# Two hybrid layers, then sparse and differential attention layers with MLPs

A Trainium2 kernel in Tile, and a series of changes to it. Each change is traced through the code, then its result is given.

The kernel first records its operations in a `Plan`, which derives dependencies from the elements each operation reads and writes, assigns slots, fixes an order for the Tensor, Vector, Scalar and Sync queues, and emits it; the framework supplies the semaphores. Weights arrive in `raw` tiles and are split into `hi` and `lo` parts, so that three matmuls into a PSUM bank stand for one product of higher precision. Two `first_layer` passes are followed by a sparse-attention layer and a differential-attention layer, each with a projection, an MLP and layer norms. The modulation vectors of these layers come from small units queued in `pending`, which `background` records between weight loads and `need` records by force. `quiet[0]` holds back the unforced ones.

## The inputs

The reference program's inputs, by name, type and shape:

~~~text
x: float32 [1, 256, 1024]
positions: int32 [1, 256]
norm_w: float32 [2, 1024]
w_in: float32 [2, 1024, 5376]
attn_sinks: float32 [2, 8]
hgrn_norm_w: float32 [2, 128]
w_up_attn: float32 [2, 512, 1024]
w_up_hgrn: float32 [2, 512, 1024]
w_out: float32 [2, 1024, 1024]
lb_logits: float32 [2, 512]
final_norm_w: float32 [1024]
c_2: float32 [1, 1024]
rel_bias_2: float32 [32, 16]
ada_w_2: float32 [2, 1024, 6144]
ada_b_2: float32 [2, 6144]
ln_g_2: float32 [2, 2, 1024]
ln_b_2: float32 [2, 2, 1024]
a_w_in_2: float32 [1, 1024, 1864]
a_kv_norm_2: float32 [1, 256]
a_w_uk_2: float32 [1, 16, 64, 256]
a_w_uv_2: float32 [1, 16, 256, 64]
a_w_o_2: float32 [1, 1024, 1024]
b_w_in_2: float32 [1, 1024, 3072]
b_lambda_2: float32 [1, 4, 64]
b_subln_2: float32 [1, 128]
b_w_o_2: float32 [1, 1024, 1024]
mlp_w1_2: float32 [2, 1024, 4096]
mlp_w2_2: float32 [2, 4096, 1024]
~~~

## The kernel

This version passes the check below. Parts that the changes do not touch are left out, as marked.

~~~python
import bisect
import math
from contextlib import ExitStack
import numpy as np
import concourse.bass as bass
import concourse.tile as tile
from concourse import mybir
from concourse._compat import with_exitstack
F32 = mybir.dt.float32
F32R = mybir.dt.float32r
I32 = mybir.dt.int32
AF = mybir.ActivationFunctionType
ALU = mybir.AluOpType
AX = mybir.AxisListType
P = 128
T = 256
D = 1024
KD = D // P
DEPTH = 2
NEG = -1e30
HOLD = 130.0
GAP = 10000.0
HOLDERS = ("V", "S")
LEAD = 300
ADA0, ADA1, ADA2 = 0, 1, (1, 1, 1, 1, 1)
QUIET = (True, False, False, True)
CYCLIC = ("raw", "hi", "lo")
SLOTS = {"raw": 3, "hi": 5, "lo": 5, "s4": 20, "tmp": 4, "s2": 9, "s1": 5, "s16": 48, "bankA": 4, "bankB": 4}
TAKEN = -3e38
DN_ALPHA = (2 * DEPTH) ** 0.25
LAM_INIT = 0.8 - 0.6 * math.exp(-0.3 * 1)
LEVELS = (1, 2, 4, 8, 16, 32, 64)
C_ID = 0
C_WIN = C_ID + P
C_TRI = C_WIN + P
C_TREE = C_TRI + P
C_RST = C_TREE + 64 * len(LEVELS)
C_FREQ = C_RST + 64
C_HOT = C_FREQ + 8
C_ONE = C_HOT + 384
C_END = C_ONE + 1
# ... lines 42 to 63 left out
class XT:
    def __init__(self, hi, lo):
        self.parts = hi, lo
    def at(self, part, k, s):
        t = self.parts[part]
        per = t[0].shape[1]
        return t[k // per][:, k % per, s]
    def blk(self, part, k0, n, s):
        t = self.parts[part]
        per = t[0].shape[1]
        return t[k0 // per][:, k0 % per:k0 % per + n, s]
# ... lines 75 to 88 left out
    def __init__(self, root, parts, idx, steps):
        self.root, self.parts, self.idx, self.steps = root, parts, idx, steps
    @property
    def shape(self):
        return (self.parts[1] - self.parts[0],) + self.idx.shape
    def __getitem__(self, key):
        if not isinstance(key, tuple):
            key = (key,)
        p, rest = key[0], key[1:]
        a, b, _ = p.indices(self.parts[1] - self.parts[0])
        parts = (self.parts[0] + a, self.parts[0] + b)
        return View(self.root, parts, self.idx[rest] if rest else self.idx, self.steps + (("get", key),))
    def bitcast(self, dt):
        return View(self.root, self.parts, self.idx, self.steps + (("bitcast", dt),))
    def to_broadcast(self, shape):
        return View(self.root, self.parts, np.broadcast_to(self.idx, tuple(shape[1:])),
                    self.steps + (("to_broadcast", shape),))
    def rearrange(self, pattern, **sizes):
        left, right = (side.replace("(", " ( ").replace(")", " ) ").split()[1:] for side in pattern.split("->"))
        groups, cur, names = [], None, []
        for tok in left:
            if tok == "(":
                cur = []
            elif tok == ")":
                groups.append(cur)
                cur = None
            elif cur is not None:
                cur.append(tok)
            else:
                groups.append([tok])
        dims = []
        for g, size in zip(groups, self.idx.shape, strict=True):
            known = 1
            for n in g:
                known *= sizes.get(n, 1)
            for n in g:
                dims.append(sizes.get(n, size // known))
                names.append(n)
        out = self.idx.reshape(dims)
        order, merged, cur = [], [], None
        for tok in right:
            if tok == "(":
                cur = []
            elif tok == ")":
                merged.append(cur)
                cur = None
            else:
                order.append(names.index(tok))
                if cur is not None:
                    cur.append(tok)
                else:
                    merged.append([tok])
        out = out.transpose(order)
        size = dict(zip(names, dims))
        shape = []
        for g in merged:
            n = 1
            for t in g:
                n *= size[t]
            shape.append(n)
        return View(self.root, self.parts, out.reshape(shape), self.steps + (("rearrange", (pattern, sizes)),))
# ... lines 150 to 161 left out
    def mask(self):
        flat = np.unique(self.idx)
        a, b = int(flat[0]), int(flat[-1]) + 1
        return (a, b, None if b - a == flat.size else flat)
def overlap(x, y):
# ... lines 167 to 171 left out
    if m[2] is None:
        return bool(((n[2] >= m[0]) & (n[2] < m[1])).any())
    if n[2] is None:
        return bool(((m[2] >= n[0]) & (m[2] < n[1])).any())
    return bool(np.intersect1d(m[2], n[2], assume_unique=True).size)
def covers(x, y):
    (p, m), (q, n) = x, y
    if p[0] > q[0] or p[1] < q[1] or m[0] > n[0] or m[1] < n[1]:
        return False
    if m[2] is None:
        return True
    if n[2] is None:
        return False
    return m[2].size >= n[2].size and bool(np.isin(n[2], m[2], assume_unique=True).all())
class Op:
    __slots__ = ("eng", "call", "args", "kw", "cost", "prio", "preds", "succs", "tiles", "n", "left", "ready", "start", "end",
                 "table", "kind", "begin", "anchor", "due", "late")
WAIT = {("S", "S"): 153.0, ("S", "V"): 142.0, ("S", "PE"): 271.0, ("S", "SP"): 80.0,
        ("V", "S"): 128.0, ("V", "V"): 127.0, ("V", "PE"): 256.0, ("V", "SP"): 80.0,
        ("PE", "S"): 197.0, ("PE", "V"): 196.0, ("PE", "PE"): 0.0, ("PE", "SP"): 140.0,
        ("SP", "S"): 908.0, ("SP", "V"): 908.0, ("SP", "PE"): 978.0, ("SP", "SP"): 908.0}
class Plan:
    WINDOW, COLUMNS = 3413.333, 3060.0
    def __init__(self, slots):
        self.ops = []
        self.tiles = []
        self.slots = slots
        self.anchor = True
        self.names = {}
    def tile(self, cls, shape, dtype, name):
        n = self.names[name] = self.names.get(name, -1) + 1
        t = Logical(self, cls, shape, dtype, f"{name}_{n}")
        self.tiles.append(t)
        return t.view
    def op(self, eng, call, args, kw, outs, ins, cost, table=None, kind=""):
        o = Op()
        o.eng, o.call, o.args, o.kw, o.cost, o.table, o.kind = eng, call, args, kw, cost, table, kind
        o.n = len(self.ops)
        o.anchor = self.anchor
        o.preds, o.succs, o.tiles = set(), [], []
        for views, write in ((ins, False), (outs, True)):
            for v in views:
                t = v.root
                if t not in o.tiles:
                    o.tiles.append(t)
                    t.users.append(o)
                key = ((0, 128), (0, 1 << 30, None)) if t.whole else (v.parts, v.mask())
                keep = []
                for rec in t.seen:
                    q, w, k = rec
                    if q is o:
                        keep.append(rec)
                        continue
                    hit = (write or w or (t.whole and q.eng != eng)) and overlap(key, k)
                    if hit:
                        o.preds.add(q)
                    if not (write and hit and covers(key, k)):
                        keep.append(rec)
                keep.append((o, write, key))
                t.seen = keep
        for q in o.preds:
            q.succs.append(o)
        self.ops.append(o)
        return o
    def after(self, o, q):
        if q is not None and q is not o and q not in o.preds:
            o.preds.add(q)
            q.succs.append(o)
# ... lines 240 to 261 left out
    def schedule(self, engines, table_cost=1283.0, hwdge=450.0, dma_first=1150.0):
        WINDOW, COLUMNS = self.WINDOW, self.COLUMNS
        self.deadlines(CYCLIC)
        passed = {}
        full = [False, 0]
        def pe_end(s, cost, cols):
            per = cols / cost
            while cost > 1e-6:
# ... lines 270 to 395 left out
    def emit(self, make):
        for o in self.order:
            for t in o.tiles:
                if t.real is None:
                    t.real = make(t)
            res = lambda v: v.resolve() if isinstance(v, View) else v
            o.call(*[res(v) for v in o.args], **{k: res(v) for k, v in o.kw.items()})
class Recorder:
    def __init__(self, plan, eng, real, cost):
        self._p, self._e, self._r, self._c = plan, eng, real, cost
    def __getattr__(self, name):
        def record(*args, **kw):
            views = [v for v in args if isinstance(v, View)] + [v for v in kw.values() if isinstance(v, View)]
            outs = [args[0]] if isinstance(args[0], View) else []
# ... lines 410 to 420 left out
TABLES = {AF.Exp: "exp", AF.Sigmoid: "sigmoid", AF.Ln: "ln", AF.Sin: "sin"}
def free_size(v):
    n = 1
    for s in v.shape[1:]:
        n *= s
    return n
def cost_vector(name, args, kw):
    n = free_size(args[0])
    psum = any(isinstance(v, View) and v.root.whole for v in args)
# ... lines 430 to 445 left out
    return c, None, ""
def cost_scalar(name, args, kw):
    n = free_size(args[0])
    c = (51 if args[1].root.whole else 94) + n / 1.2
    c += 93 * ("accum_out" in kw) + 93 * sum(isinstance(kw.get(k), View) for k in ("scale", "bias"))
    return c, TABLES.get(args[2]), ""
def cost_tensor(name, args, kw):
    if name == "transpose":
        return 107.0, 256.0, "pe"
    n = free_size(args[2])
    share = args[1].shape[0] / 128.0
    if args[1].root.dtype == F32R:
        return 2 + max(n, 256) / 2.4, n * share, "pe"
    return 4 + max(4 * n, 512) / 2.4, 4 * n * share, "pe"
def cost_dma(name, args, kw):
    v = args[0] if isinstance(args[0], View) else args[1]
    run = min(x.shape[-1] for x in args if hasattr(x, "shape"))
    return free_size(v) * 4 * v.shape[0] / 360.0 * (2 if run < 128 else 1), None, "dma"
def raw_view(v, fn):
    return View(v.root, v.parts, v.idx, v.steps + (("raw", fn),))
def rows(ap, off, n, parts=P):
    return bass.AP(tensor=ap.tensor, offset=ap.offset + off, ap=[[0, parts], [1, n]])
def record(nc, plan, a, out, dbg):
    slots = plan.slots
    V = Recorder(plan, "V", nc.vector, cost_vector)
    S = Recorder(plan, "S", nc.scalar, cost_scalar)
    PE = Recorder(plan, "PE", nc.tensor, cost_tensor)
    SP = Recorder(plan, "SP", nc.sync, cost_dma)
    def fixed(shape, dt, name):
        cls = "fixed_" + name
        slots[cls] = 1
        return plan.tile(cls, shape, dt, name)
    def dram(shape, name):
        cls = "dram"
        slots[cls] = slots.get(cls, 0) + 1
        return plan.tile(cls, shape, F32, name)
    def big(name, dt=F32):
        return plan.tile("s4", [P, 1024], dt, name)
    def tmpE(name):
        return plan.tile("tmp", [P, 1024], F32, name)
    tmpW = tmpE
    def half(name, dt=F32):
        return plan.tile("s2", [P, 512], dt, name)
    def small(name, n=16, dt=F32):
        return plan.tile("s16" if n <= 16 else "s1", [P, n], dt, name)
    def bankA(name):
        return plan.tile("bankA", [P, 512], F32, name)
    def bankB(name):
        return plan.tile("bankB", [P, 512], F32, name)
    def tt(o, x, y, op):
        return V.tensor_tensor(o, x, y, op=op)
    def stt(o, x, s, y, op0, op1, **kw):
        return V.scalar_tensor_tensor(o, x, s, y, op0=op0, op1=op1, **kw)
    def ts(o, x, s1, s2_, op0, op1=None):
        if op1 is None:
            return V.tensor_scalar(o, x, s1, None, op0=op0)
        return V.tensor_scalar(o, x, s1, s2_, op0=op0, op1=op1)
    def act(o, x, f, **kw):
        return S.activation(o, x, f, **kw)
    def later_load(dst, src):
        q = plan.ops[max(0, len(plan.ops) - 1 - LEAD)]
        plan.after(SP.dma_start(dst, src), q)
    def mm(o, l, r, first, last=False):
        return PE.matmul(o, l, r, start=first, stop=last, skip_group_check=True)
    def dump(name, ap):
        if name in dbg:
            SP.dma_start(dbg[name], ap)
    MUL, ADD, SUB, MAX, MIN = ALU.mult, ALU.add, ALU.subtract, ALU.max, ALU.min
# ... lines 514 to 519 left out
    def wunit(src, k, n, name):
        raw = plan.tile("raw", [P, 2048], F32, "raw")
        rv = raw[:, :k * n].rearrange("p (k n) -> p k n", k=k)
        SP.dma_start(rv, src)
        return split(rv, k, n, name)
    def split(rv, k, n, name):
        per = 1024 // n
        outs = []
        for k0 in range(0, k, per):
            kk = min(per, k - k0)
            hi = plan.tile("hi", [P, 1024], F32R, "whi")
            lo = plan.tile("lo", [P, 1024], F32R, "wlo")
# ... lines 532 to 534 left out
            tt(l, rv[:, k0:k0 + kk], h.bitcast(F32), SUB)
            outs += [(h[:, j], l[:, j]) for j in range(kk)]
        return outs
    def wcols(w, nk, c0, n, name):
        wv = w.rearrange("(k p) n -> p k n", p=P)
        per = max(1, 2048 // n)
        res = []
        for k0 in range(0, nk, per):
            kk = min(per, nk - k0)
            res += wunit(wv[:, k0:k0 + kk, c0:c0 + n], kk, n, name)
            background(1)
        return res
    def mm3_tok(o, xT, k, tb, w, first, last):
        s = slice(tb * P, tb * P + P)
        mm(o, xT.at(0, k, s), w[0], first)
        mm(o, xT.at(0, k, s), w[1], False)
        mm(o, xT.at(1, k, s), w[0], False, last)
    def mm3_feat(o, wh, wl, xT, k, s, first, last):
        mm(o, wh, xT.at(0, k, s), first)
        mm(o, wh, xT.at(1, k, s), False)
        mm(o, wl, xT.at(0, k, s), False, last)
    def gemm_tok(xT, ws, n, evac):
        nk = len(ws)
        for tb in range(2):
            o = bankA("gt")
            for k in range(nk):
                mm3_tok(o[:, :n], xT, k, tb, ws[k], k == 0, k == nk - 1)
            evac(tb, o[:, :n])
    def gemm_feat(xT, ws, n, evac):
        nk = len(ws)
        for c in range(0, n // P, 2):
            o = bankA("gf").rearrange("p (c t) -> p c t", c=2)
            for cc in range(2):
                cs = slice((c + cc) * P, (c + cc + 1) * P)
                for k in range(nk):
                    mm3_feat(o[:, cc], ws[k][0][:, cs], ws[k][1][:, cs], xT, k, slice(0, T),
                             cc == 0 and k == 0, False)
            evac(c // 2, o)
    def gemm_out(w, xT, evac):
        acc = [[bankA("go") for _ in range(2)] for _ in range(2)]
        for kh in range(2):
            ws = [wunit(w.rearrange("(k p) n -> p k n", p=P)[:, 4 * kh:4 * kh + 4, 512 * ch:512 * ch + 512], 4, 512,
                        "wo") for ch in range(2)]
            background(2)
            for i in range(4):
                tb, ch = (i % 2, i // 2) if kh == 0 else (i // 2, i % 2)
                for k in range(4):
                    mm3_tok(acc[tb][ch], xT, 4 * kh + k, tb, ws[ch][k], kh == 0 and k == 0, kh == 1 and k == 3)
        for tb in range(2):
            evac(tb, acc[tb])
    def new_xT(name, nk=8):
        return XT(*([big(f"{name}{w}{i}", F32R).rearrange("p (k t) -> p k t", k=4) for i in range(nk // 4)]
                    for w in "hl"))
    def new_xT4(name):
        return new_xT(name, 4)
    def to_xT(src, xT, k0, tb, n=4, dst=None):
        o = bankB("tr").rearrange("p (k t) -> p k t", k=4)
        for j in range(n):
            PE.transpose(o[:, j], src[:, j * P:(j + 1) * P], ident)
        s = slice(tb * P, tb * P + P)
        put_xT(o[:, :n], xT, k0, n, s)
    def to_xT_affine(src, xT, k0, tb, A, B=None):
        o = bankB("tr").rearrange("p (k t) -> p k t", k=4)
        for j in range(4):
            PE.transpose(o[:, j], src[:, j * P:(j + 1) * P], ident)
        s = slice(tb * P, tb * P + P)
        hi, lo = (xT.blk(w, k0, 4, s) for w in (0, 1))
        f = half("aff").rearrange("p (k t) -> p k t", k=4)
        for j in range(4):
            sc = A[:, k0 + j:k0 + j + 1]
            sh = None if B is None else B[:, k0 + j:k0 + j + 1]
            if k0 == 0:
                if B is None:
                    ts(f[:, j], o[:, j], sc, None, MUL)
                else:
                    ts(f[:, j], o[:, j], sc, sh, MUL, ADD)
            elif B is None:
                act(f[:, j], o[:, j], AF.Copy, scale=sc)
            else:
                act(f[:, j], o[:, j], AF.Identity, scale=sc, bias=sh)
        act(hi, f, AF.Copy)
        tt(lo, f, hi.bitcast(F32), SUB)
    def put_xT(src, xT, k0, n, s):
        hi = xT.blk(0, k0, n, s)
        act(hi, src, AF.Copy)
        tt(xT.blk(1, k0, n, s), src, hi.bitcast(F32), SUB)
    def rsqrt(dst, ssq, n, scale, eps):
        v = small("rv", 8)[:, :n]
        y = small("ry", 8)[:, :n]
        t = small("rt", 8)[:, :n]
        b = small("rb", 8, I32)[:, :n]
        s26 = 2.0 ** 26
        ts(v, ssq, scale * s26, eps * s26, MUL, ADD)
        ts(b, v.bitcast(I32), 1, None, ALU.logical_shift_right)
        ts(y.bitcast(I32), b, -1.0, float(0xDF3759DF - 2 ** 32), MUL, ADD)
        for i, c in enumerate((3.0, 12.0, 768.0)):
            if n == 1:
                stt(t, y, v, y, MUL, MUL)
            else:
                tt(t, y, y, MUL)
                tt(t, t, v, MUL)
            stt(dst if i == 2 else y, t, c, y, SUB, MUL)
    pending = []
    quiet = [False]
    derived = set()
    def background(n, force=False):
        for _ in range(n):
            if pending and (force or not quiet[0]):
                go = pending.pop(0)
                if go is not None:
                    go()
    def need(what):
        while what not in derived:
            background(1, True)
    xsrc = a["x"].rearrange("o (b p) d -> p (o b) d", p=P)
    SP.dma_start(x[:, 0], xsrc[:, 0])
    SP.dma_start(cst, a["consts"])
    SP.dma_start(x[:, 1], xsrc[:, 1])
    vec1, vec2 = half("vec1")[:, :P], half("vec2")[:, :P]
    VG, VB, VF, VC, VL, VN = 0, 32, 64, 72, 80, 88
    V.memset(vec1, 0.0)
    V.memset(vec2, 0.0)
    for r0, name, n in ((VG, "ln_g_2", 32), (VB, "ln_b_2", 32), (VF, "final_norm_w", 8), (VC, "c_2", 8),
                        (VL, "lb_logits", 8), (VN, "norm_w", 16)):
        s = a[name]
        SP.dma_start(vec1[r0:r0 + n], bass.AP(tensor=s.tensor, offset=s.offset, ap=[[P, n], [1, P]]))
    s = a["ada_b_2"]
    SP.dma_start(vec2[:96], bass.AP(tensor=s.tensor, offset=s.offset, ap=[[P, 96], [1, P]]))
    pos_i = fixed([P, 2], I32, "pos_i")
    SP.dma_start(pos_i, a["positions"].rearrange("o (b p) -> p (o b)", p=P))
# ... lines 665 to 691 left out
    CC = fixed([P, 2, 16], F32, "CC")
    SS = fixed([P, 2, 16], F32, "SS")
# ... lines 694 to 699 left out
    MAGIC = 1.5 * 2.0 ** 23
# ... lines 701 to 722 left out
    SH_T, SC_T, G_T, SH_C, SC_C, G_C = range(6)
    def ada_split(l, sp):
        accs = {}
        def unit(u):
            def go():
                raw = plan.tile("raw", [P, 2048], F32, "raw")
                rv = raw.rearrange("p (k n) -> p k n", k=2)
                wv = a["ada_w_2"][l].rearrange("(k p) n -> p k n", p=P)
                SP.dma_start(rv, wv[:, 2 * u:2 * u + 2, sp * D:(sp + 1) * D])
                if u == 0:
                    accs["a"] = big("acc")
                acc = accs["a"]
                for k in range(2):
                    kk = 2 * u + k
                    if kk == 0:
                        ts(acc, rv[:, k], sc_col[:, 0:1], None, MUL)
                    else:
                        stt(acc, rv[:, k], sc_col[:, kk:kk + 1], acc, MUL, ADD)
                if u == 3:
                    o = bankB("ad")
                    plan.anchor = False
                    for j in range(8):
                        PE.matmul(o[:, j:j + 1], acc[:, j * P:(j + 1) * P], one, start=j == 0, stop=True,
                                  skip_group_check=True)
                    plan.anchor = True
                    tt(modc[l][:, sp], o[:, :8], col2[:, l * 48 + sp * 8:l * 48 + sp * 8 + 8], ADD)
            return go
        return [unit(u) for u in range(4)]
    grow_d = [[dram([8, P], f"grow{l}{i}") for i in range(2)] for l in range(DEPTH)]
    affA = [fixed([P, 2, 8], F32, f"affA{l}") for l in range(DEPTH)]
    affB = [fixed([P, 2, 8], F32, f"affB{l}") for l in range(DEPTH)]
    def derive_aff(l, i):
        c = modc[l]
        sc, sh = (SC_T, SH_T) if i == 0 else (SC_C, SH_C)
        def go():
            derived.add(("aff", l, i))
            if i == 0 and l == 0:
                stt(affA[l][:, i], c[:, sc], 1.0, col1[:, VF:VF + 8], ADD, MUL)
                V.tensor_copy(affB[l][:, i], c[:, sh])
                return
            n = 16 * l + 8 * i - 8 if i == 0 else 16 * l
            stt(affA[l][:, i], c[:, sc], 1.0, col1[:, VG + n:VG + n + 8], ADD, MUL)
            stt(affB[l][:, i], c[:, sc], 1.0, col1[:, VB + n:VB + n + 8], ADD, MUL)
            tt(affB[l][:, i], affB[l][:, i], c[:, sh], ADD)
        return go
    def derive_g(l, i):
        def go():
            derived.add(("g", l, i))
            d = small("gp1", 8)
            ts(d, modc[l][:, G_T if i == 0 else G_C], 1.0, None, ADD)
            o = bankB("dr")
            plan.anchor = False
            PE.transpose(o[:8, :P], d, ident)
            plan.anchor = True
            r = small("drow", P)
            V.tensor_copy(r[:8], o[:8, :P])
            SP.dma_start(grow_d[l][i], r[:8])
        return go
    def g_row(l, i):
        need(("g", l, i))
        t = big("grow")
        later_load(t, raw_view(grow_d[l][i], lambda ap: bass.AP(tensor=ap.tensor, offset=ap.offset, ap=[[0, P], [1, D]])))
        return t
    def in_row(ap, off, name, n=D):
        t = big(name)
        later_load(t[:, :n], rows(ap, off, n))
        return t
    def ada(l, sps, then, spacing):
        us = [u for sp in sps for u in ada_split(l, sp)]
        for u in us:
            pending.extend([None] * spacing + [u])
        pending.extend(then)
    pending.extend([None] * ADA0)
    ada(0, (SC_T, SH_T), [derive_aff(0, 0)], ADA1)
    ada(0, (G_T,), [derive_g(0, 0)], ADA1)
    ada(0, (SC_C, SH_C), [derive_aff(0, 1)], ADA1)
    def softmax_group(banks, biases, nh, nk, den, nm, name, sink=None, pre=None):
        mx = small("mx")
        ps = []
        for j in range(2):
            s = half("sc" + name)
            sv = s[:, :nh * nk].rearrange("p (h k) -> p h k", h=nh)
            bv = banks[j][:, :nh * nk].rearrange("p (h k) -> p h k", h=nh)
# ... lines 806 to 809 left out
        n = 2 * nh
        if sink is None:
            ts(nm[:, :n], mx[:, :n], -1.0, None, MUL)
        else:
# ... lines 814 to 835 left out
    def normed(tb):
        ssq = small("ssq", 8)
        h = tmpE("h")
        act(h, x[:, tb], AF.Square, accum_out=ssq[:, :1])
        rs = small("rs", 8)
        rsqrt(rs[:, :1], ssq[:, :1], 1, 1.0 / D, 1e-6)
        ts(h, x[:, tb], rs[:, :1], None, MUL)
        return h, rs
    def silu_tok(ws, xT, name):
        t = big(name)
        def evac(tb, o):
            d = t[:, tb * 512:(tb + 1) * 512]
            act(d, o, AF.Sigmoid)
            tt(d, d, o, MUL)
        gemm_tok(xT, ws, 512, evac)
        return t
    def first_layer(l):
# ... lines 853 to 856 left out
        for tb in range(2):
            h, _ = normed(tb)
            for q in range(2):
                to_xT_affine(h[:, q * 512:(q + 1) * 512], xT, 4 * q, tb, col1[:, VN + 8 * l:VN + 8 * l + 8])
        vh = big("vh")
        def evac_v(tb, o):
            act(vh[:, tb * 512:(tb + 1) * 512], o, AF.Copy)
        gemm_tok(xT, wcols(w, KD, 2304, 512, "i"), 512, evac_v)
        quiet[0] = True
        kin, lf, qin = big("kin"), tmpW("lf"), big("qin")
        v4 = lambda t: t.rearrange("p (h t) -> p h t", h=4)
        def evac_f(c, o):
            d = slice(2 * c, 2 * c + 2)
            act(v4(lf)[:, d], o, AF.Sigmoid)
            act(v4(kin)[:, d], o, AF.Sigmoid, scale=-1.0)
            for h in range(2 * c, 2 * c + 2):
                ts(v4(lf)[:, h], v4(lf)[:, h], oml[:, l, h:h + 1], lb[:, l, h:h + 1], MUL, ADD)
                ts(v4(kin)[:, h], v4(kin)[:, h], oml[:, l, h:h + 1], None, MUL)
        gemm_feat(xT, wcols(w, KD, 1792, 512, "f"), 512, evac_f)
        def evac_q(c, o):
            d = slice(2 * c, 2 * c + 2)
            act(v4(qin)[:, d], o, AF.Sigmoid)
            tt(v4(qin)[:, d], v4(qin)[:, d], o, MUL)
        gemm_feat(xT, wcols(w, KD, 1280, 512, "q"), 512, evac_q)
        tiny = tmpE("tiny")
        BIG = 2.0 ** 80
# ... lines 883 to 894 left out
        AT = big("AT")
# ... lines 896 to 903 left out
        def pairs(t, m_):
            return t.rearrange("p (n two m) -> p n two m", two=2, m=m_)
        for li, m_ in enumerate(LEVELS):
            E = tmpE("E")
            W = tmpW("W")
# ... lines 909 to 930 left out
        E = tmpE("E")
        W = tmpW("W")
# ... lines 933 to 947 left out
        AX_ = half("AX")
# ... lines 949 to 979 left out
        def evac_aq(tb, o):
            act(qkv[tb][:, :512], o, AF.Copy, scale=0.125)
        gemm_tok(xT, wq, 512, evac_aq)
        def evac_kv(tb, o):
            act(qkv[tb][:, 512:768], o, AF.Copy)
# ... lines 985 to 1010 left out
        for tb in range(2):
# ... lines 1012 to 1016 left out
            for p0, p1 in groups:
# ... lines 1018 to 1033 left out
                for c in range(2 * nh):
                    h = 2 * p0 + c
                    for kb in range(nk // P):
                        mm(o_ps[:, h * 64:(h + 1) * 64], pT[c, kb],
                           qkv[kb][:, 640 + 64 * (h // 4):704 + 64 * (h // 4)], firsto, kb == nk // P - 1)
                        firsto = False
            ao = half("ao")
            tt(ao.rearrange("p (h d) -> p h d", d=64), o_ps.rearrange("p (h d) -> p h d", d=64),
               rden[:, :, None].to_broadcast([P, 8, 64]), MUL)
            tt(ao, ao, zz[:, tb * 512:(tb + 1) * 512], MUL)
            dump(f"a{l}{tb}", ao)
            to_xT(ao, aT, 0, tb)
        quiet[0] = False
        mT = new_xT("mT")
        for ch in range(2):
            gates = []
            for gi, c0 in ((0, 3328), (1, 4352)):
                gt = big(f"gate{gi}").rearrange("p (c t) -> p c t", c=4)
                def evac_g(c, o):
                    act(gt[:, 2 * c:2 * c + 2], o, AF.Copy)
                gemm_feat(xT, wcols(w, KD, c0 + 512 * ch, 512, "gate"), 512, evac_g)
                act(gt, gt, AF.Sigmoid)
# ... lines 1056 to 1074 left out
        def evac_o(tb, banks):
            for ch in range(2):
                xs = x[:, tb, 512 * ch:512 * ch + 512]
                tt(xs, xs, banks[ch], ADD)
        gemm_out(a["w_out"][l], mT, evac_o)
        dump(f"x{l}", x)
    def relative_bias():
        o = bankB("rb")
        q = plan.ops[-1]
        plan.after(PE.matmul(o[:16, :384], relx[:33], cst[:33, C_HOT:C_HOT + 384], start=True, stop=True), q)
        grow = half("grow")[:16, :384]
        V.tensor_copy(grow, o[:16, :384])
        skew = dram([16, P, 384], "skew")
        SP.dma_start(skew, grow[:, None, :].to_broadcast([16, P, 384]))
        return skew
    for l in range(DEPTH):
        first_layer(l)
        if l == 0:
            skew = relative_bias()
        if dbg.get("stop") == f"first{l}":
            return
    quiet[0] = False
    need(("aff", 0, 0))
    tbias = [big(f"tbias{g}").rearrange("p (h k) -> p h k", h=4) for g in range(4)]
    for g in range(4):
        off = 4 * g * P * 384 + P - 1
        later_load(tbias[g], raw_view(skew, lambda ap, off=off: bass.AP(
            tensor=ap.tensor, offset=ap.offset + off, ap=[[383, P], [P * 384, 4], [1, 256]])))
    fw = in_row(a["final_norm_w"], 0, "fw")
    xT = new_xT("hT")
    for tb in range(2):
        h, rs = normed(tb)
        for q in range(2):
            to_xT_affine(h[:, q * 512:(q + 1) * 512], xT, 4 * q, tb, affA[0][:, 0], affB[0][:, 0])
        tt(x[:, tb], h, fw, MUL)
    dump("xf", x)
    def layer_norm(tb, banks, g1, gr, br, xT, A, B):
        t, h = tmpW("lnt"), tmpE("lnh")
        sm = small("lsm")
        col = lambda i: sm[:, i:i + 1]
        halves = [slice(0, 512), slice(512, 1024)]
        for q, s in enumerate(halves):
            tt(t[:, s], banks[q], g1[:, s], MUL)
            stt(t[:, s], x[:, tb, s], DN_ALPHA, t[:, s], MUL, ADD, accum_out=col(q))
            if q == 0:
                ts(col(2), col(0), -2.0 / D, None, MUL)
            act(h[:, s], t[:, s], AF.Square, bias=col(2), accum_out=col(3 + q))
        tt(col(5), col(0), col(1), ADD)
        stt(col(7), col(5), -1.0 / D, col(2), MUL, SUB)
        stt(col(8), col(7), -1.0, col(7), MUL, MUL)
        ts(col(6), col(5), -1.0 / D, None, MUL)
        tt(col(9), col(3), col(4), ADD)
        stt(col(10), col(9), 1.0 / D, col(8), MUL, ADD)
        rs = small("rs", 8)
        rsqrt(rs[:, :1], col(10), 1, 1.0, 1e-5)
        if xT is None:
            for s in halves:
                stt(t[:, s], t[:, s], col(6), gr[:, s], ADD, MUL)
                stt(x[:, tb, s], t[:, s], rs[:, :1], br[:, s], MUL, ADD)
                SP.dma_start(out.rearrange("o (b p) d -> p (o b) d", p=P)[:, tb, s], x[:, tb, s])
            return
        for q, s in enumerate(halves):
            if q == 0:
                ts(t[:, s], t[:, s], col(6), rs[:, :1], ADD, MUL)
            else:
                tt(col(11), col(6), rs[:, :1], MUL)
                act(t[:, s], t[:, s], AF.Identity, scale=rs[:, :1], bias=col(11))
            to_xT_affine(t[:, s], xT, 4 * q, tb, A, B)
        tt(t, t, gr, MUL)
        tt(x[:, tb], t, br, ADD)
    def out_proj(w, mT, l, xT):
        quiet[0] = QUIET[1 + 2 * l]
        need(("aff", l, 1))
        g1 = g_row(l, 0)
        gr, br = in_row(a["ln_g_2"], (2 * l) * D, "lng"), in_row(a["ln_b_2"], (2 * l) * D, "lnb")
        gemm_out(w, mT, lambda tb, banks: layer_norm(tb, banks, g1, gr, br, xT, affA[l][:, 1], affB[l][:, 1]))
    def mlp(l, xT, xT_next):
        quiet[0] = False
        last = l == DEPTH - 1
        acc = [[bankA("dn") for _ in range(2)] for _ in range(2)]
        w2v = a["mlp_w2_2"][l].rearrange("(k p) n -> p k n", p=P)
        for f in range(8):
            w1 = wcols(a["mlp_w1_2"][l], KD, 512 * f, 512, "w1")
            uT = new_xT4("uT")
            if f < 2:
                for tb in range(2):
                    o = bankB("uo")
                    for k in range(KD):
                        mm3_tok(o, xT, k, tb, w1[k], k == 0, k == KD - 1)
                    r = half("ur")
                    act(r, o, AF.Relu)
                    act(r, r, AF.Square)
                    to_xT(r, uT, 0, tb)
            else:
                for c in range(2):
                    o = bankB("uo").rearrange("p (c t) -> p c t", c=2)
                    for cc in range(2):
                        cs = slice((2 * c + cc) * P, (2 * c + cc + 1) * P)
                        for k in range(KD):
                            mm3_feat(o[:, cc], w1[k][0][:, cs], w1[k][1][:, cs], xT, k, slice(0, T),
                                     cc == 0 and k == 0, False)
                    r = half("ur").rearrange("p (c t) -> p c t", c=2)
                    act(r, o, AF.Relu)
                    act(r, r, AF.Square)
                    hi, lo = (uT.blk(w_, 2 * c, 2, slice(0, T)) for w_ in (0, 1))
                    V.tensor_copy(hi, r)
                    tt(lo, r, hi.bitcast(F32), SUB)
            w2 = []
            for k in range(0, 4, 2):
                w2 += wunit(w2v[:, 4 * f + k:4 * f + k + 2], 2, 1024, "w2")
                background(1)
            for tb in range(2):
                for ch in range(2):
                    for k in range(4):
                        cs = slice(512 * ch, 512 * ch + 512)
                        mm3_tok(acc[tb][ch], uT, k, tb, (w2[k][0][:, cs], w2[k][1][:, cs]),
                                f == 0 and k == 0, f == 7 and k == 3)
        if not last:
            need(("aff", l + 1, 0))
        g1 = g_row(l, 1)
        gr, br = in_row(a["ln_g_2"], (2 * l + 1) * D, "lng"), in_row(a["ln_b_2"], (2 * l + 1) * D, "lnb")
        A, B = (None, None) if last else (affA[l + 1][:, 0], affB[l + 1][:, 0])
        for tb in range(2):
            layer_norm(tb, acc[tb], g1, gr, br, xT_next, A, B)
    def dsa(xT, mT):
        quiet[0] = QUIET[0]
        w = a["a_w_in_2"][0]
        wv = w.rearrange("(k p) n -> p k n", p=P)
        kvn = in_row(a["a_kv_norm_2"], 0, "kvn", 256)
        cT = XT(*([half("cT" + w_, F32R).rearrange("p (k t) -> p k t", k=2)] for w_ in "hl"))
        ikT = half("ikT")[:, :T]
        iw = [small("iw", 8) for _ in range(2)]
        iscale = 8 ** -0.5 * 64 ** -0.5
        def evac_c(tb, o):
            ssq, rs = small("ssq", 8), small("rs", 8)
            ck = half("ck")
            ik = small("ik", P)
            act(ck[:, 256:], o[:, :256], AF.Square, accum_out=ssq[:, :1])
            act(ik.rearrange("p (e d) -> p e d", e=2), o[:, None, 256:320].to_broadcast([P, 2, 64]), AF.Copy)
            rsqrt(rs[:, :1], ssq[:, :1], 1, 1.0 / 256, 1e-5)
            stt(ck[:, :256], o[:, :256], rs[:, :1], kvn[:, :256], MUL, MUL)
            ts(iw[tb], o[:, 320:328], iscale, None, MUL)
            o2 = bankB("tc")
# ... lines 1218 to 1221 left out
        for k0 in (0, 4):
            raw = plan.tile("raw", [P, 2048], F32, "raw")
# ... lines 1224 to 1230 left out
        def evac_iq(tb, o):
            iq = half("iq")
            act(iq, o, AF.Copy)
            o2 = bankB("ti")
            for i in range(4):
                PE.transpose(o2[:, i * P:(i + 1) * P], iq[:, i * P:(i + 1) * P], ident)
            act(iqT[:, :, tb * P:(tb + 1) * P], o2.rearrange("p (i t) -> p i t", i=4), AF.Copy)
# ... lines 1238 to 1278 left out
        raw = plan.tile("raw", [P, 2048], F32, "raw")
        ukr = raw.rearrange("p (i r) -> p i r", i=8)
        SP.dma_start(ukr, uk)
        for q in range(2):
            wt = []
            for rc in range(2):
# ... lines 1285 to 1287 left out
                hi = plan.tile("hi", [P, 1024], F32R, "whi")[:, :512]
                lo = plan.tile("lo", [P, 1024], F32R, "wlo")[:, :512]
# ... lines 1290 to 1292 left out
            def evac_k(c, o):
                act(kT[q][:, 2 * c:2 * c + 2], o, AF.Copy)
# ... lines 1295 to 1297 left out
        raw = plan.tile("raw", [P, 2048], F32, "raw")
# ... lines 1299 to 1304 left out
            def evac_vv(tb, o):
                act(vt[tb][:, cs], o, AF.Copy)
# ... lines 1307 to 1309 left out
        for hg in range(2):
            def evac_q(c, o):
                act(qT[hg][:, 2 * c:2 * c + 2], o, AF.Copy, scale=0.125)
            gemm_feat(xT, wcols(w, KD, 512 * hg, 512, "dq"), 512, evac_q)
            for tb in range(2):
# ... lines 1315 to 1319 left out
                for p0 in range(0, 4, nh):
# ... lines 1321 to 1338 left out
                    for c in range(2 * nh):
                        h = 2 * p0 + c
                        hv = 8 * hg + h
                        for kb in range(nk // P):
                            mm(o_ps[:, h * 64:(h + 1) * 64], pT[c, kb], vt[kb][:, hv * 64:(hv + 1) * 64],
                               firsto, kb == nk // P - 1)
                            firsto = False
                ao = half("ao")
                tt(ao.rearrange("p (h d) -> p h d", d=64), o_ps.rearrange("p (h d) -> p h d", d=64),
                   rden[:, :, None].to_broadcast([P, 8, 64]), MUL)
                dump(f"dsa{tb}{hg}", ao)
                to_xT(ao, mT, 4 * hg, tb)
    def diff(xT, mT):
        quiet[0] = QUIET[2]
        w = a["b_w_in_2"][0]
        lr = small("lr", 256)
        later_load(lr, rows(a["b_lambda_2"], 0, 256))
        pr = small("lp", 256)
        l4 = lr.rearrange("p (m two d) -> p m two d", two=2, d=64)
        prv = pr[:, :P].rearrange("p (m d) -> p m d", d=64)
# ... lines 1359 to 1362 left out
        lam = small("lam", 8)
        tt(lam[:, :1], ls[:, 2:3], ls[:, 3:4], SUB)
        ts(lam[:, :1], lam[:, :1], LAM_INIT, None, ADD)
        sub = small("sub", P)
# ... lines 1367 to 1375 left out
            def evac_vv(tb, o):
                act(vt[tb][:, cs], o, AF.Copy)
            gemm_tok(xT, wcols(w, KD, 2048 + 512 * ch, 512, "bv"), 512, evac_vv)
        for hg in range(2):
            def evac_q(c, o):
                act(qT[hg][:, 2 * c:2 * c + 2], o, AF.Copy, scale=0.125)
            def evac_k(c, o):
                act(kT[hg][:, 2 * c:2 * c + 2], o, AF.Copy)
            gemm_feat(xT, wcols(w, KD, 512 * hg, 512, "bq"), 512, evac_q)
            gemm_feat(xT, wcols(w, KD, 1024 + 512 * hg, 512, "bk"), 512, evac_k)
            for tb in range(2):
# ... lines 1387 to 1390 left out
                for p0 in range(0, 4, nh):
# ... lines 1392 to 1411 left out
                    for n_, (i, kb) in enumerate(todo):
                        h = p0 + i
                        hv = 4 * hg + h
                        mm(o_ps[:, h * P:(h + 1) * P], pt[:, n_ * P:(n_ + 1) * P], vt[kb][:, hv * P:(hv + 1) * P],
                           firsto, kb == nk // P - 1)
                        firsto = False
                sq = half("sq")
                act(sq, o_ps, AF.Square)
                r4, rr = small("r4", 8), small("rr", 8)
                V.tensor_reduce(r4[:, :4], sq.rearrange("p (h d) -> p h d", h=4), AX.X, ADD)
                rsqrt(rr[:, :4], r4[:, :4], 4, 1.0 / P, 1e-5)
                ao = half("ao")
                av = ao.rearrange("p (h d) -> p h d", h=4)
                tt(av, o_ps.rearrange("p (h d) -> p h d", h=4), rr[:, :4, None].to_broadcast([P, 4, P]), MUL)
                tt(av, av, sub[:, None, :].to_broadcast([P, 4, P]), MUL)
                dump(f"diff{tb}{hg}", ao)
                to_xT(ao, mT, 4 * hg, tb)
    for l, sps, then, spacing in ((0, (G_C,), derive_g(0, 1), ADA2[0]), (1, (SC_T, SH_T), derive_aff(1, 0), ADA2[1]),
                                  (1, (G_T,), derive_g(1, 0), ADA2[2]), (1, (SC_C, SH_C), derive_aff(1, 1), ADA2[3]),
                                  (1, (G_C,), derive_g(1, 1), ADA2[4])):
        ada(l, sps, [then], spacing)
    mT = new_xT("mT")
    dsa(xT, mT)
    if dbg.get("stop") == "dsa":
        return
    xT = new_xT("hT")
    out_proj(a["a_w_o_2"][0], mT, 0, xT)
# ... lines 1439 to 1442 left out
    mT = new_xT("hT")
    diff(xT2, mT)
    xT = new_xT("mT")
    out_proj(a["b_w_o_2"][0], mT, 1, xT)
    dump("xa1", x)
    mlp(1, xT, None)
@with_exitstack
def kernel_body(ctx: ExitStack, tc: tile.TileContext, a, out, dbg=None):
    nc = tc.nc
    plan = Plan(dict(SLOTS))
    record(nc, plan, a, out, dbg or {})
    plan.time = plan.schedule(("PE", "V", "S", "SP"))
    if dbg is not None:
        dbg["plan"] = plan
    sb = ctx.enter_context(tc.tile_pool(name="sb", bufs=1))
    ps = ctx.enter_context(tc.tile_pool(name="ps", bufs=1, space=bass.MemoryType.PSUM))
    dp = ctx.enter_context(tc.tile_pool(name="dp", bufs=1, space=bass.MemoryType.DRAM))
    ctx.enter_context(tc.manual_schedule())
    def make(t):
        pool = ps if t.whole else dp if t.cls == "dram" else sb
        tag = t.name if t.cls == "dram" else f"{t.cls}_{t.slot}"
        return pool.tile(list(t.shape), t.dtype, name=t.name, tag=tag, bufs=1)
    plan.emit(make)
_INS = ["x", "positions", "norm_w", "w_in", "attn_sinks", "hgrn_norm_w", "w_up_attn", "w_up_hgrn", "w_out",
# ... lines 1467 to 1469 left out
def kernel(**inputs):
# ... lines 1471 to 1477 left out
    for name in _INS + ["consts"]:
        arr = host_consts() if name == "consts" else _np.ascontiguousarray(inputs[name])
        arrays[f"in_{name}_dram"] = arr
        aps[name] = nc.dram_tensor(f"in_{name}_dram", arr.shape, _mybir.dt.from_np(arr.dtype),
                                   kind="ExternalInput").ap()
    out = nc.dram_tensor("out_0_dram", (1, T, D), _mybir.dt.float32, kind="ExternalOutput").ap()
# ... lines 1484 to 1488 left out
~~~

## The check

Each version is built for the chip and then run in the instruction-level simulator with its race detector on. The run must end, and the outputs must be finite and agree with the reference within bounds. A version can fail by a data race (a PSUM bank conflict among them), a semaphore race, a deadlock, NaN or inf, wrong values, a read of memory that it has not written, or a refusal by the build. The simulator fills memory that was never written with NaN and refuses most reads of bytes that still belong to an earlier tile. Tile gives a tile its slot at its first write; tiles of one tag take their slots in the order in which the code first writes them, while other ready work may be reordered; a deadlock over slots is found when the kernel is built.

## Change 1, to the kernel above

~~~diff
--- before.py
+++ after.py
@@ -1094,7 +1094,7 @@
         if dbg.get("stop") == f"first{l}":
             return
     quiet[0] = False
-    need(("aff", 0, 0))
+    need(("aff", 0, 1))
     tbias = [big(f"tbias{g}").rearrange("p (h k) -> p h k", h=4) for g in range(4)]
     for g in range(4):
         off = 4 * g * P * 384 + P - 1
~~~

The wait ahead of the `tbias` loads now pops `pending` until `("aff", 0, 1)` is in `derived`, in place of `("aff", 0, 0)`. Two things are to be checked: whether the writes of `affA[0][:, 0]` and `affB[0][:, 0]` are still recorded before `to_xT_affine` reads them, and whether the extra `ada_split` units forced here find `raw`, `s4` and `bankB` slots without a deadlock.

`pending` is taken from the front by `pending.pop(0)`. With `ADA0` at 0 and `ADA1` at 1 it starts as 17 entries ending in `derive_aff(0, 0)`, 9 ending in `derive_g(0, 0)` and 17 ending in `derive_aff(0, 1)`, 43 in all. Popping through entry 43 passes entry 17, so both writes to `[:, 0]` are recorded ahead of `to_xT_affine`, and `Plan.op` gives its reads an edge on them. `derive_aff(0, 1)` writes `[:, 1]`, which is other elements. The loop ends because `go` itself adds the key to `derived`.

A forced unit loads one `raw`, and its two Vector operations read it within the same `go`. One `acc` per split lives from `u == 0` to `u == 3`, and splits follow one another. The `ad` bank is filled by eight matmuls and read by one `tt` in a single `go`. The `s4` tiles asked for next, four `tbias`, `fw` and four of `hT`, make nine, or ten with an `acc`, against 20 slots. No unit waits for a tile that a later operation must free.

Verdict: it passes the check.

Result: the version passed the check.

## Change 2, on top of change 1

~~~diff
--- before.py
+++ after.py
@@ -22,8 +22,8 @@
 GAP = 10000.0
 HOLDERS = ("V", "S")
 LEAD = 300
-ADA0, ADA1, ADA2 = 0, 1, (1, 1, 1, 1, 1)
-QUIET = (True, False, False, True)
+ADA0, ADA1, ADA2 = 0, 1, (3, 3, 3, 3, 3)
+QUIET = (True, False, True, True)
 CYCLIC = ("raw", "hi", "lo")
 SLOTS = {"raw": 3, "hi": 5, "lo": 5, "s4": 20, "tmp": 4, "s2": 9, "s1": 5, "s16": 48, "bankA": 4, "bankB": 4}
 TAKEN = -3e38
@@ -1189,8 +1189,6 @@
                         cs = slice(512 * ch, 512 * ch + 512)
                         mm3_tok(acc[tb][ch], uT, k, tb, (w2[k][0][:, cs], w2[k][1][:, cs]),
                                 f == 0 and k == 0, f == 7 and k == 3)
-        if not last:
-            need(("aff", l + 1, 0))
         g1 = g_row(l, 1)
         gr, br = in_row(a["ln_g_2"], (2 * l + 1) * D, "lng"), in_row(a["ln_b_2"], (2 * l + 1) * D, "lnb")
         A, B = (None, None) if last else (affA[l + 1][:, 0], affB[l + 1][:, 0])
@@ -1446,6 +1444,9 @@
     out_proj(a["b_w_o_2"][0], mT, 1, xT)
     dump("xa1", x)
     mlp(1, xT, None)
+    osrc = out.rearrange("o (b p) d -> p (o b) d", p=P)
+    for tb in range(2):
+        SP.dma_start(osrc[:, tb], x[:, tb])
 @with_exitstack
 def kernel_body(ctx: ExitStack, tc: tile.TileContext, a, out, dbg=None):
     nc = tc.nc
~~~

The change widens the `ADA2` spacing, sets `QUIET[2]` to True, removes `need(("aff", l + 1, 0))` from `mlp`, and stores `x` to `out` again at the end. Two things are to be checked: whether the closing `osrc` stores are ordered against the stores in `layer_norm` to the same bytes, and whether `derive_aff(1, 0)` is recorded before `mlp(0)` reads `affA[1][:, 0]` and `affB[1][:, 0]`.

`out` is not a `View`, so the only access `Plan.op` sees in a closing store is its read of `x[:, tb]`. Its last writers are the two `stt(x[:, tb, s], ...)` of `layer_norm`, and nothing writes `x` after them. Both sets of stores therefore carry the same values, and the contents of `out` do not decide the outcome.

With spacing 3 the second queue holds `derive_g(0, 1)` at entry 17 and, after eight units of four entries each, `derive_aff(1, 0)` at entry 50. `dsa` sets `quiet[0]` to True, so its `background` calls pop nothing. `out_proj` for layer 0 pops 2 in each of two `kh` trips, 4 in all. `mlp(0)` pops 2 in `wcols` and 2 for `w2` in each of eight `f` trips, 32 in all. That makes 36 of the 50.

`g_row(0, 1)` finds entry 17 done and pops nothing. `layer_norm` then passes `affA[1][:, 0]` to `to_xT_affine`, where `ts(f[:, j], o[:, j], sc, sh, MUL, ADD)` reads it with no write recorded. The write, recorded later, is ordered behind this read, so the scale comes from memory never written.

Verdict: it reads memory that it has not written, or goes out of bounds.

Result: the version read memory that it had not written, or went out of bounds.

~~~text
RuntimeError: Attempt to read data for sbuf tensor affA1_0_7596 (id: 1092) accessed memory that's uninitialized
~~~

## Change 3, on top of change 1

~~~diff
--- before.py
+++ after.py
@@ -22,8 +22,8 @@
 GAP = 10000.0
 HOLDERS = ("V", "S")
 LEAD = 300
-ADA0, ADA1, ADA2 = 0, 1, (1, 1, 1, 1, 1)
-QUIET = (True, False, False, True)
+ADA0, ADA1, ADA2 = 0, 1, (3, 3, 3, 3, 3)
+QUIET = (True, False, True, True)
 CYCLIC = ("raw", "hi", "lo")
 SLOTS = {"raw": 3, "hi": 5, "lo": 5, "s4": 20, "tmp": 4, "s2": 9, "s1": 5, "s16": 48, "bankA": 4, "bankB": 4}
 TAKEN = -3e38
~~~

The change raises every `ADA2` spacing from 1 to 3 and sets `QUIET[2]` to True, so the second layers' modulation units are recorded later. Two things are to be checked: whether each reader of `affA`, `affB` and `grow_d` is still preceded by a `need` that forces its derivation, and whether the units then forced in a burst fit the `raw`, `s4` and `bankB` slots.

The second queue now has 117 entries: `derive_g(0, 1)` at 17, `derive_aff(1, 0)` at 50, `derive_g(1, 0)` at 67, `derive_aff(1, 1)` at 100 and `derive_g(1, 1)` at 117. `g_row` calls `need(("g", l, i))` before its load, `out_proj` calls `need(("aff", l, 1))`, and `mlp` calls `need(("aff", l + 1, 0))` unless it is the last. Layer 0's first pair is forced ahead of `tbias`. `need` passes `force` as True, so a set `quiet[0]` does not stop it, and every reader follows its writer.

`dsa` is quiet, `out_proj` pops 4 and `mlp(0)` 32, so the `need` there forces entries 37 to 50, which hold four units. `diff` and the second `out_proj` are quiet, so entries 51 to 100 are forced there, twelve units. Each unit reads its `raw` to the end within its own `go`. Splits run one after another, so one `acc` is open, and each `ad` bank is emptied by the `tt` beside its matmuls. The four `dn` accumulators held across the first burst are `bankA`, a separate class, so every burst tile finds a slot freed by earlier operations.

Verdict: it passes the check.

Result: the version passed the check.

## Change 4, to the kernel above

This one passes the check and is taken as given; a later change starts from it.

~~~diff
--- before.py
+++ after.py
@@ -552,7 +552,7 @@
     def mm3_feat(o, wh, wl, xT, k, s, first, last):
         mm(o, wh, xT.at(0, k, s), first)
         mm(o, wh, xT.at(1, k, s), False)
-        mm(o, wl, xT.at(0, k, s), False, last)
+        mm(o, wl, xT.at(0, k, s), False)
     def gemm_tok(xT, ws, n, evac):
         nk = len(ws)
         for tb in range(2):
~~~

## Change 5, on top of change 4

~~~diff
--- before.py
+++ after.py
@@ -548,7 +548,7 @@
         s = slice(tb * P, tb * P + P)
         mm(o, xT.at(0, k, s), w[0], first)
         mm(o, xT.at(0, k, s), w[1], False)
-        mm(o, xT.at(1, k, s), w[0], False, last)
+        mm(o, xT.at(1, k, s), w[0], False)
     def mm3_feat(o, wh, wl, xT, k, s, first, last):
         mm(o, wh, xT.at(0, k, s), first)
         mm(o, wh, xT.at(1, k, s), False)
~~~

The last matmul of `mm3_tok` no longer passes `last`, so its groups, like those of `mm3_feat`, end with `stop` False. Two things are to be checked: whether the `bankA` and `bankB` sums may be read by `evac`, `layer_norm` and the Relu `act` of `mlp` when no matmul of the group sets `stop`, and whether `start` on the first matmul alone separates successive groups reusing a bank.

`mm` hands `last` to `stop` and passes `skip_group_check=True`. A group in `gemm_tok` issues three matmuls per `k`; a `go` bank in `gemm_out` receives 24 and a `dn` bank in `mlp` 96. Every one of them after the first adds its product whether or not it carries `stop`: the Trainium skill, "PSUM — Partial Sum Buffer", finds that the last-matmul flag has no observable effect. What orders the reads of `evac`, `layer_norm` and that `act` is the dependency, since `Plan.op` keys a PSUM tile by its whole bank and chains the read behind the final matmul's write. The Trainium skill, "TensorE: Matmul & The Clock Gate", has matmuls complete in program order, so the earlier terms are in the sum.

`start` is True for the first matmul of a group alone: `k == 0` in `gemm_tok` and for `uo` with `f < 2`, `kh == 0 and k == 0` in `gemm_out`, `f == 0 and k == 0` in `mlp`. It clears the written bits of the whole 2 KiB bank and overwrites, so a reused bank adds nothing old. The four `go` and four `dn` accumulators are separate 512-column tiles, each filling a bank, so no group's `start` cuts into another.

Verdict: it passes the check.

Result: the version passed the check.

## Change 6, on top of change 3

~~~diff
--- before.py
+++ after.py
@@ -23,7 +23,7 @@
 HOLDERS = ("V", "S")
 LEAD = 300
 ADA0, ADA1, ADA2 = 0, 1, (3, 3, 3, 3, 3)
-QUIET = (True, False, True, True)
+QUIET = (False, False, False, False)
 CYCLIC = ("raw", "hi", "lo")
 SLOTS = {"raw": 3, "hi": 5, "lo": 5, "s4": 20, "tmp": 4, "s2": 9, "s1": 5, "s16": 48, "bankA": 4, "bankB": 4}
 TAKEN = -3e38
@@ -599,19 +599,14 @@
             PE.transpose(o[:, j], src[:, j * P:(j + 1) * P], ident)
         s = slice(tb * P, tb * P + P)
         hi, lo = (xT.blk(w, k0, 4, s) for w in (0, 1))
+        if B is None:
+            for j in range(4):
+                act(hi[:, j], o[:, j], AF.Copy, scale=A[:, k0 + j:k0 + j + 1])
+                stt(lo[:, j], o[:, j], A[:, k0 + j:k0 + j + 1], hi[:, j].bitcast(F32), MUL, SUB)
+            return
         f = half("aff").rearrange("p (k t) -> p k t", k=4)
         for j in range(4):
-            sc = A[:, k0 + j:k0 + j + 1]
-            sh = None if B is None else B[:, k0 + j:k0 + j + 1]
-            if k0 == 0:
-                if B is None:
-                    ts(f[:, j], o[:, j], sc, None, MUL)
-                else:
-                    ts(f[:, j], o[:, j], sc, sh, MUL, ADD)
-            elif B is None:
-                act(f[:, j], o[:, j], AF.Copy, scale=sc)
-            else:
-                act(f[:, j], o[:, j], AF.Identity, scale=sc, bias=sh)
+            ts(f[:, j], o[:, j], A[:, k0 + j:k0 + j + 1], B[:, k0 + j:k0 + j + 1], MUL, ADD)
         act(hi, f, AF.Copy)
         tt(lo, f, hi.bitcast(F32), SUB)
     def put_xT(src, xT, k0, n, s):
@@ -636,16 +631,16 @@
             stt(dst if i == 2 else y, t, c, y, SUB, MUL)
     pending = []
     quiet = [False]
-    derived = set()
-    def background(n, force=False):
+    def background(n):
         for _ in range(n):
-            if pending and (force or not quiet[0]):
+            if pending and not quiet[0]:
                 go = pending.pop(0)
                 if go is not None:
                     go()
-    def need(what):
-        while what not in derived:
-            background(1, True)
+    def flush():
+        quiet[0] = False
+        while pending:
+            background(1)
     xsrc = a["x"].rearrange("o (b p) d -> p (o b) d", p=P)
     SP.dma_start(x[:, 0], xsrc[:, 0])
     SP.dma_start(cst, a["consts"])
@@ -755,7 +750,6 @@
         c = modc[l]
         sc, sh = (SC_T, SH_T) if i == 0 else (SC_C, SH_C)
         def go():
-            derived.add(("aff", l, i))
             if i == 0 and l == 0:
                 stt(affA[l][:, i], c[:, sc], 1.0, col1[:, VF:VF + 8], ADD, MUL)
                 V.tensor_copy(affB[l][:, i], c[:, sh])
@@ -767,7 +761,6 @@
         return go
     def derive_g(l, i):
         def go():
-            derived.add(("g", l, i))
             d = small("gp1", 8)
             ts(d, modc[l][:, G_T if i == 0 else G_C], 1.0, None, ADD)
             o = bankB("dr")
@@ -779,7 +772,6 @@
             SP.dma_start(grow_d[l][i], r[:8])
         return go
     def g_row(l, i):
-        need(("g", l, i))
         t = big("grow")
         later_load(t, raw_view(grow_d[l][i], lambda ap: bass.AP(tensor=ap.tensor, offset=ap.offset, ap=[[0, P], [1, D]])))
         return t
@@ -1093,8 +1085,7 @@
             skew = relative_bias()
         if dbg.get("stop") == f"first{l}":
             return
-    quiet[0] = False
-    need(("aff", 0, 1))
+    flush()
     tbias = [big(f"tbias{g}").rearrange("p (h k) -> p h k", h=4) for g in range(4)]
     for g in range(4):
         off = 4 * g * P * 384 + P - 1
@@ -1110,41 +1101,23 @@
     dump("xf", x)
     def layer_norm(tb, banks, g1, gr, br, xT, A, B):
         t, h = tmpW("lnt"), tmpE("lnh")
-        sm = small("lsm")
-        col = lambda i: sm[:, i:i + 1]
-        halves = [slice(0, 512), slice(512, 1024)]
-        for q, s in enumerate(halves):
+        for q in range(2):
+            s = slice(512 * q, 512 * q + 512)
             tt(t[:, s], banks[q], g1[:, s], MUL)
-            stt(t[:, s], x[:, tb, s], DN_ALPHA, t[:, s], MUL, ADD, accum_out=col(q))
-            if q == 0:
-                ts(col(2), col(0), -2.0 / D, None, MUL)
-            act(h[:, s], t[:, s], AF.Square, bias=col(2), accum_out=col(3 + q))
-        tt(col(5), col(0), col(1), ADD)
-        stt(col(7), col(5), -1.0 / D, col(2), MUL, SUB)
-        stt(col(8), col(7), -1.0, col(7), MUL, MUL)
-        ts(col(6), col(5), -1.0 / D, None, MUL)
-        tt(col(9), col(3), col(4), ADD)
-        stt(col(10), col(9), 1.0 / D, col(8), MUL, ADD)
+        sm = small("lsm", 8)
+        stt(t, x[:, tb], DN_ALPHA, t, MUL, ADD, accum_out=sm[:, :1])
+        ts(sm[:, 1:2], sm[:, :1], -1.0 / D, None, MUL)
+        act(h, t, AF.Square, bias=sm[:, 1:2], accum_out=sm[:, 2:3])
         rs = small("rs", 8)
-        rsqrt(rs[:, :1], col(10), 1, 1.0, 1e-5)
-        if xT is None:
-            for s in halves:
-                stt(t[:, s], t[:, s], col(6), gr[:, s], ADD, MUL)
-                stt(x[:, tb, s], t[:, s], rs[:, :1], br[:, s], MUL, ADD)
-                SP.dma_start(out.rearrange("o (b p) d -> p (o b) d", p=P)[:, tb, s], x[:, tb, s])
-            return
-        for q, s in enumerate(halves):
-            if q == 0:
-                ts(t[:, s], t[:, s], col(6), rs[:, :1], ADD, MUL)
-            else:
-                tt(col(11), col(6), rs[:, :1], MUL)
-                act(t[:, s], t[:, s], AF.Identity, scale=rs[:, :1], bias=col(11))
-            to_xT_affine(t[:, s], xT, 4 * q, tb, A, B)
+        rsqrt(rs[:, :1], sm[:, 2:3], 1, 1.0 / D, 1e-5)
+        ts(t, t, sm[:, 1:2], rs[:, :1], ADD, MUL)
+        if xT is not None:
+            for q in range(2):
+                to_xT_affine(t[:, q * 512:(q + 1) * 512], xT, 4 * q, tb, A, B)
         tt(t, t, gr, MUL)
         tt(x[:, tb], t, br, ADD)
     def out_proj(w, mT, l, xT):
         quiet[0] = QUIET[1 + 2 * l]
-        need(("aff", l, 1))
         g1 = g_row(l, 0)
         gr, br = in_row(a["ln_g_2"], (2 * l) * D, "lng"), in_row(a["ln_b_2"], (2 * l) * D, "lnb")
         gemm_out(w, mT, lambda tb, banks: layer_norm(tb, banks, g1, gr, br, xT, affA[l][:, 1], affB[l][:, 1]))
@@ -1189,8 +1162,6 @@
                         cs = slice(512 * ch, 512 * ch + 512)
                         mm3_tok(acc[tb][ch], uT, k, tb, (w2[k][0][:, cs], w2[k][1][:, cs]),
                                 f == 0 and k == 0, f == 7 and k == 3)
-        if not last:
-            need(("aff", l + 1, 0))
         g1 = g_row(l, 1)
         gr, br = in_row(a["ln_g_2"], (2 * l + 1) * D, "lng"), in_row(a["ln_b_2"], (2 * l + 1) * D, "lnb")
         A, B = (None, None) if last else (affA[l + 1][:, 0], affB[l + 1][:, 0])
@@ -1446,6 +1417,9 @@
     out_proj(a["b_w_o_2"][0], mT, 1, xT)
     dump("xa1", x)
     mlp(1, xT, None)
+    osrc = out.rearrange("o (b p) d -> p (o b) d", p=P)
+    for tb in range(2):
+        SP.dma_start(osrc[:, tb], x[:, tb])
 @with_exitstack
 def kernel_body(ctx: ExitStack, tc: tile.TileContext, a, out, dbg=None):
     nc = tc.nc
~~~

The change replaces `need` by one `flush` before the second layers, clears `QUIET`, simplifies `to_xT_affine` and `layer_norm`, and moves the `out` stores to the end. Two things are to be checked: whether `background` calls alone record each `derive_aff` and `derive_g` before its `affA`, `affB` or `grow_d` is read, and whether `layer_norm` still computes mean and variance over all of `t`.

`flush` empties the first queue, and the second is appended after it with `ADA2` spacing 3. Its `derive_aff(1, 0)` is entry 50 and `derive_aff(1, 1)` entry 100. With `QUIET` cleared, the printed `background` calls pop 4 for `dq` in `dsa`, 4 in `gemm_out` and 32 in `mlp(0)`, 40 in all; the left-out lines of `dsa` would have to add ten more to reach entry 50. `mlp` no longer forces anything, so its `layer_norm` hands `affA[1][:, 0]` to `to_xT_affine` before any write of it is recorded. The `ts` there reads the column as a scale from unwritten memory, and the write recorded later is ordered behind that read.

A second fault has the same form: `diff` adds 12 pops and the next `gemm_out` 4, 56 from the printed calls against entry 100, so `affA[1][:, 1]`, and `grow_d[1][0]` with entry 67, also lack their writers in `out_proj` for layer 1. `mlp(0)` comes ahead of that and meets the fault first.

`layer_norm` itself holds. `stt(t, x[:, tb], ...)` accumulates all 1024 columns, the bias is that sum times `-1.0 / D`, and `AF.Square` accumulates the squared deviations over all of `t`.

Verdict: it reads memory that it has not written, or goes out of bounds.

Result: the version read memory that it had not written, or went out of bounds.

~~~text
RuntimeError: Attempt to read data for sbuf tensor affA1_0_7576 (id: 1086) accessed memory that's uninitialized
~~~
